# A change to a kernel

A Trainium2 kernel in Tile. Each change is traced through the code before it is run; then its result is given, and at the end why.

## The inputs

From the reference program:

~~~python
D_MODEL = 1024
BATCH = 1
SEQ = 512
DEPTH = 2
CHUNK = 64
N_MIXERS = 2
N_A_LAYERS = (DEPTH + 1) // 2
N_B_LAYERS = DEPTH // 2
PLE_DIM = 256
FFN_HIDDEN = 2816
ML_HEADS = 4
ML_DQK = D_MODEL // 4
ML_DV = D_MODEL // 2
ML_INNER = ML_HEADS * ML_DV
ML_QK = ML_HEADS * ML_DQK
ML_CONV = 4
ML_IN_COLS = 2 * ML_QK + 2 * ML_INNER + 2 * ML_HEADS
GM_BLOCK = 128
GM_GROUPS = 8
GM_WIDTH = 2 * D_MODEL
GM_GDIM = GM_WIDTH // GM_GROUPS
DN_ALPHA = (2.0 * DEPTH) ** 0.25
DN_BETA = (8.0 * DEPTH) ** -0.25
LN_EPS = 1e-5
kernel_name = 'hybrid_mlstm_gmlp_macaron_deepnorm'
_drawn_inputs = setup_inputs
def setup_inputs(seed: int = 0) -> dict:
    key = jax.random.key(seed)
    ks = jax.random.split(key, 32)
    nrm = lambda k, shape: jax.random.normal(k, shape, jnp.float32)
    D, F = D_MODEL, FFN_HIDDEN
    ml_b_in = 0.02 * nrm(ks[8], (N_A_LAYERS, ML_IN_COLS))
    ml_b_in = ml_b_in.at[:, -ML_HEADS:].add(jnp.linspace(3.0, 6.0, ML_HEADS, dtype=jnp.float32))
    return {
        'x': nrm(ks[0], (BATCH, SEQ, D)),
        'p': nrm(ks[1], (DEPTH, BATCH, SEQ, PLE_DIM)),
        'ln_g': 1.0 + 0.02 * nrm(ks[2], (DEPTH, 4, D)),
        'ln_b': 0.02 * nrm(ks[3], (DEPTH, 4, D)),
        'ffn1_wgu': nrm(ks[4], (DEPTH, D, 2 * F)) * D ** -0.5,
        'ffn1_wd': nrm(ks[5], (DEPTH, F, D)) * (F ** -0.5 * DN_BETA),
        'ffn2_wgu': nrm(ks[6], (DEPTH, D, 2 * F)) * D ** -0.5,
        'ffn2_wd': nrm(ks[7], (DEPTH, F, D)) * (F ** -0.5 * DN_BETA),
        'ml_w_in': nrm(ks[9], (N_A_LAYERS, D, ML_IN_COLS)) * D ** -0.5,
        'ml_b_in': ml_b_in,
        'ml_conv': nrm(ks[10], (N_A_LAYERS, ML_CONV, 2 * ML_QK)) * ML_CONV ** -0.5,
        'ml_norm_g': 1.0 + 0.02 * nrm(ks[11], (N_A_LAYERS, ML_INNER)),
        'ml_w_out': nrm(ks[12], (N_A_LAYERS, ML_INNER, D)) * (ML_INNER ** -0.5 * DN_BETA),
        'gm_w_in': nrm(ks[13], (N_B_LAYERS, D, 2 * GM_WIDTH)) * D ** -0.5,
        'gm_b_in': 0.02 * nrm(ks[14], (N_B_LAYERS, 2 * GM_WIDTH)),
        'gm_vn_g': 1.0 + 0.02 * nrm(ks[15], (N_B_LAYERS, GM_WIDTH)),
        'gm_vn_b': 0.02 * nrm(ks[16], (N_B_LAYERS, GM_WIDTH)),
        'gm_ws': nrm(ks[17], (N_B_LAYERS, GM_GROUPS, GM_BLOCK, GM_BLOCK)) * GM_BLOCK ** -0.5,
        'gm_bs': 1.0 + 0.02 * nrm(ks[18], (N_B_LAYERS, GM_GROUPS, GM_BLOCK)),
        'gm_w_out': nrm(ks[19], (N_B_LAYERS, GM_WIDTH, D)) * (GM_WIDTH ** -0.5 * DN_BETA),
        'ple_wp': nrm(ks[20], (DEPTH, PLE_DIM, D)) * (PLE_DIM ** -0.5 * DN_BETA),
        'ple_wg': nrm(ks[21], (DEPTH, D, D)) * D ** -0.5,
        'ple_bg': 0.02 * nrm(ks[22], (DEPTH, D)),
    }
def setup_inputs(seed=0):
    import zlib
    import numpy as np
    out = dict(_drawn_inputs(seed))
    spreads = {}
    factors = {'ml_norm_g': 23.067,
     'gm_b_in': 7.543,
     'gm_vn_g': 37.043,
     'gm_vn_b': 39.154,
     'gm_bs': 34.094,
     'ple_bg': 24.51}
    for name, (base, spread) in spreads.items():
        noise = np.random.default_rng([zlib.crc32(name.encode()), seed]).standard_normal(out[name].shape)
        drawn = base * np.exp(spread * noise) if base else spread * noise
        out[name] = __import__('jax').numpy.asarray(drawn.astype(out[name].dtype))
    for name, factor in factors.items():
        out[name] = (out[name] * factor).astype(out[name].dtype)
    return out
~~~

## The kernel

This version passes the check below.

~~~python
from collections import deque
from contextlib import ExitStack
import concourse.bass as bass
import concourse.tile as tile
from concourse import mybir
from concourse.masks import make_identity
from concourse._compat import with_exitstack
F32 = mybir.dt.float32
F32R = mybir.dt.float32r
AF = mybir.ActivationFunctionType
OP = mybir.AluOpType
PSUM = bass.MemoryType.PSUM
DRAM = bass.MemoryType.DRAM
P = 128
D = 1024
KB = D // P
SEQ = 512
TB = SEQ // P
DEPTH = 2
HID = 2816
HB = HID // P
HEADS = 4
DQK = 256
DV = 512
QK = HEADS * DQK
INNER = HEADS * DV
HV = DV // 2
CONV = 4
GW = 2 * D
GRP = 8
PLE = 256
ALPHA = (2.0 * DEPTH) ** 0.25
EPS = 1e-5
NEG = -1e30
RAW_BUFS = 3
W_BUFS = 6
class Weights:
    def __init__(self, nc, raw_pool, split_pool):
        self.nc, self.raw_pool = nc, raw_pool
        self.pools = {"main": split_pool, "rows": None}
        self.loads, self.order = [], []
        self.left, self.raws = [], []
        self.next_split = 0
        self.ready = deque()
        self.free = {"main": W_BUFS, "rows": 0, "none": 0}
        self.held = []
    def add(self, *loads, kind="main"):
        first = len(self.loads)
        self.loads.extend(ap for ap, _ in loads)
        self.left.extend(len(views) for _, views in loads)
        for i in range(len(loads[0][1])):
            self.order.extend((first + j, views[i], kind) for j, (_, views) in enumerate(loads))
    def load(self):
        j = len(self.raws)
        if j >= len(self.loads) or (j >= RAW_BUFS and self.left[j - RAW_BUFS]):
            return False
        ap = self.loads[j]
        _, a, b = ap.shape
        raw = self.raw_pool.tile([P, 2048], F32, name="wraw", tag="wraw")
        raw = raw[:, :a * b].rearrange("p (a b) -> p a b", a=a)
        parts = 2 if j == 0 else 1
        for i in range(parts):
            s = slice(i * a // parts, (i + 1) * a // parts)
            self.nc.sync.dma_start(raw[:, s], ap[:, s])
        self.raws.append(raw)
        return True
    def fill(self, most=1000, low=None):
        while most and self.next_split < len(self.order):
            j, view, kind = self.order[self.next_split]
            if not self.free[kind]:
                return
            while len(self.raws) <= j:
                self.load()
            raw = self.raws[j][view]
            shape = list(raw.shape)
            hi = self.pools[kind].tile(shape, F32R, name="whi", tag="whi")
            lo = self.pools[kind].tile(shape, F32R, name="wlo", tag="wlo")
            parts = 2 if self.next_split == 0 else 1
            for i in range(parts):
                s = slice(i * shape[1] // parts, (i + 1) * shape[1] // parts)
                self.nc.scalar.activation(hi[:, s], raw[:, s], AF.Copy)
                (low or self.nc.vector).tensor_sub(lo[:, s], raw[:, s], hi[:, s].bitcast(F32))
            self.ready.append((hi, lo))
            self.free[kind] -= 1
            self.next_split += 1
            self.left[j] -= 1
            most -= 1
            while self.load():
                pass
    def take(self):
        while not self.ready:
            self.refill()
        return self.ready.popleft()
    def release(self, n=1, kind="main", later=False, low=None):
        if later:
            self.held.extend([kind] * n)
        else:
            self.free[kind] += n
            self.fill(low=low)
    def refill(self, n=1):
        for kind in self.held[:n]:
            self.free[kind] += 1
        del self.held[:n]
        self.fill()
    def open_rows(self, pool, n):
        self.pools["rows"], self.free["rows"] = pool, n
@with_exitstack
def hybrid_trunk(ctx: ExitStack, tc, x, p, ln_g, ln_b, ffn1_wgu, ffn1_wd, ffn2_wgu, ffn2_wd,
                 ml_w_in, ml_b_in, ml_conv, ml_norm_g, ml_w_out,
                 gm_w_in, gm_b_in, gm_vn_g, gm_vn_b, gm_ws, gm_bs, gm_w_out,
                 ple_wp, ple_wg, ple_bg, out):
    nc = tc.nc
    ctx.enter_context(tc.manual_schedule())
    const = ctx.enter_context(tc.tile_pool(name="const", bufs=1))
    raw_pool = ctx.enter_context(tc.tile_pool(name="raw", bufs=RAW_BUFS))
    split_pool = ctx.enter_context(tc.tile_pool(name="split", bufs=W_BUFS))
    act = ctx.enter_context(tc.tile_pool(name="act", bufs=1))
    tmp = ctx.enter_context(tc.tile_pool(name="tmp", bufs=4))
    small = ctx.enter_context(tc.tile_pool(name="small", bufs=4))
    ps_up = ctx.enter_context(tc.tile_pool(name="ps_up", bufs=4, space=PSUM))
    ps_dn = ctx.enter_context(tc.tile_pool(name="ps_dn", bufs=4, space=PSUM))
    dram = ctx.enter_context(tc.tile_pool(name="dram", bufs=1, space=DRAM))
    mm = nc.tensor.matmul
    vec, sca, pool = nc.vector, nc.scalar, nc.gpsimd
    def mm3(ps, st, mv, start, stop):
        mm(ps, st[0], mv[0], start=start, stop=False)
        mm(ps, st[0], mv[1], start=False, stop=False)
        mm(ps, st[1], mv[0], start=False, stop=stop)
    def split(hi, lo, src):
        sca.activation(hi, src, AF.Copy)
        vec.tensor_sub(lo, src, hi.bitcast(F32))
    def up_bank(name):
        return ps_up.tile([P, 512], F32, name=name, tag="up")
    def dn_bank(name):
        return ps_dn.tile([P, 512], F32, name=name, tag="dn")
    def tmp_tile(name):
        return tmp.tile([P, 512], F32, name=name, tag="tmp")
    def row_ap(src, offset, n):
        return bass.AP(tensor=src.tensor, offset=src.offset + offset, ap=[[0, P], [1, n]])
    W = Weights(nc, raw_pool, split_pool)
    cols2 = [(slice(None), slice(None), slice(0, P)), (slice(None), slice(None), slice(P, 2 * P))]
    rows2 = [(slice(None), slice(0, 1)), (slice(None), slice(1, 2))]
    half4 = [(slice(None), slice(0, 2)), (slice(None), slice(2, 4))]
    def kp(w):
        return w.rearrange("(kb p) c -> p kb c", p=P)
    def w_cols(w, c0):
        return kp(w)[:, :, c0:c0 + 2 * P]
    def add_pairs(w, a0, b0):
        W.add((w_cols(w, a0), cols2), (w_cols(w, b0), cols2))
    def add_rows(w, kb, n, kind="main"):
        for k in range(kb, kb + n, 2):
            W.add((kp(w)[:, k:k + 2, :], rows2), kind=kind)
    def add_wide(w, c0, kind="main"):
        for k in (0, 4):
            W.add((kp(w)[:, k:k + 4, c0:c0 + 512], half4), kind=kind)
    FFN_CHUNKS = [2, 4, 4, 4, 4, 4]
    def ffn_weights(wgu, wd):
        at = 0
        for c, n in enumerate(FFN_CHUNKS):
            for b in range(n):
                if at in (0, HB - 1):
                    for c0 in (at * P, HID + at * P):
                        W.add((kp(wgu)[:, :, c0:c0 + P], [slice(None)]))
                elif at % 2:
                    add_pairs(wgu, at * P, HID + at * P)
                at += 1
                if b == 0 and c:
                    add_rows(wd, at - 1 - FFN_CHUNKS[c - 1], FFN_CHUNKS[c - 1], "rows")
        add_rows(wd, at - FFN_CHUNKS[-1], FFN_CHUNKS[-1], "rows")
    def ml_weights():
        win, wout = ml_w_in[0], ml_w_out[0]
        def o_w(h):
            add_rows(wout, 4 * h, 4)
        for h in range(HEADS):
            W.add((w_cols(win, h * DQK), cols2))
            W.add((w_cols(win, QK + h * DQK), cols2))
            add_wide(win, 2 * QK + h * DV)
            z0 = 2 * QK + INNER + h * DV
            W.add((w_cols(win, z0), cols2))
            W.add((w_cols(win, z0 + 2 * P), cols2))
            if h:
                o_w(h - 1)
        o_w(HEADS - 1)
    def gm_weights():
        win, wout = gm_w_in[0], gm_w_out[0]
        for c in range(4):
            add_wide(win, GW + c * 512)
        for b in range(16):
            if b in (0, 15):
                W.add((kp(win)[:, :, b * P:(b + 1) * P], [slice(None)]))
            elif b % 2:
                W.add((w_cols(win, b * P), cols2))
            if b and b % 4 == 0:
                add_rows(wout, b - 4, 4)
        add_rows(wout, 12, 4)
    def ple_weights(i):
        add_rows(ple_wp[i], 0, 2)
        add_wide(ple_wg[i], 0)
        add_wide(ple_wg[i], 512, "rows")
    ffn_weights(ffn1_wgu[0], ffn1_wd[0])
    ml_weights()
    ffn_weights(ffn2_wgu[0], ffn2_wd[0])
    ple_weights(0)
    ffn_weights(ffn1_wgu[1], ffn1_wd[1])
    gm_weights()
    ffn_weights(ffn2_wgu[1], ffn2_wd[1])
    ple_weights(1)
    xt = act.tile([P, TB, D], F32, name="xt")
    xh = act.tile([P, KB, SEQ], F32R, name="xh")
    xl = act.tile([P, KB, SEQ], F32R, name="xl")
    nc.sync.dma_start(xt[:, 0], x[0, 0:P, :])
    W.load()
    nc.sync.dma_start(xt[:, 1], x[0, P:2 * P, :])
    W.load()
    for t in (2, 3):
        nc.sync.dma_start(xt[:, t], x[0, t * P:(t + 1) * P, :])
    W.load()
    ident = const.tile([P, P], F32, name="ident")
    make_identity(nc, ident)
    eps_pow = const.tile([P, 1], F32, name="eps_pow")
    vec.memset(eps_pow, -0.5)
    def xs(kb, t0, t1):
        return xh[:, kb, t0:t1], xl[:, kb, t0:t1]
    def turn_x(t, bank=dn_bank, halves=(0, 1)):
        for g in halves:
            ps = bank("xps").rearrange("p (k c) -> p k c", k=4)
            for k in range(4):
                kb = 4 * g + k
                nc.tensor.transpose(ps[:, k], xt[:, t, kb * P:(kb + 1) * P], ident)
            dst = (slice(None), slice(4 * g, 4 * g + 4), slice(t * P, (t + 1) * P))
            sca.activation(xh[dst], ps, AF.Copy)
            vec.tensor_sub(xl[dst], ps, xh[dst].bitcast(F32))
    NCOL = 160
    cols = const.tile([P, NCOL], F32, name="cols")
    col_at = {}
    def load_columns():
        srcs = [("conv", ml_conv[0].rearrange("j (a c) -> (j a) c", c=P)),
                ("b_qk", ml_b_in[0, :2 * QK].rearrange("(a c) -> a c", c=P)),
                ("b_z", ml_b_in[0, 2 * QK + INNER:2 * QK + 2 * INNER].rearrange("(a c) -> a c", c=P)),
                ("norm_g", ml_norm_g[0].rearrange("(a c) -> a c", c=P)),
                ("b_u", gm_b_in[0, :GW].rearrange("(a c) -> a c", c=P)),
                ("vn_g", gm_vn_g[0].rearrange("(a c) -> a c", c=P)),
                ("vn_b", gm_vn_b[0].rearrange("(a c) -> a c", c=P))]
        at, tiles = 0, []
        for name, ap in srcs:
            col_at[name] = at
            n = ap.shape[0]
            done = 0
            while done < n:
                t, r = divmod(at, P)
                if t == len(tiles):
                    tiles.append(tmp.tile([P, P], F32, name=f"prow{t}", tag="pad", bufs=3))
                m = min(n - done, P - r)
                nc.gpsimd.dma_start(tiles[t][r:r + m], ap[done:done + m])
                done += m
                at += m
        assert at == NCOL
        def turn():
            ps = dn_bank("colps")
            for t, rows in enumerate(tiles):
                m = min(P, NCOL - t * P)
                nc.tensor.transpose(ps[:, t * P:t * P + m], rows[:m], ident[:m, :m])
            vec.tensor_copy(cols, ps[:, :NCOL])
        return turn
    G = 2 * HEADS
    gw = const.tile([P, KB, 2, G], F32R, name="gw")
    gbias = const.tile([2 * G, 1], F32, name="gbias")
    tri = const.tile([P, P], F32, name="tri")
    ones_r = const.tile([P, P], F32R, name="ones_r")
    all_ones = ones_r.bitcast(F32)
    def load_gates():
        o = 2 * QK + 2 * INNER
        graw = small.tile([P, KB, 8], F32, name="graw", bufs=1)
        nc.gpsimd.dma_start(graw, kp(ml_w_in[0])[:, :, o:])
        vec.memset(gbias, 0.0)
        nc.gpsimd.dma_start(gbias[:G], ml_b_in[0, o:].rearrange("(a c) -> a c", c=1))
        def finish():
            vec.tensor_copy(gw[:, :, 0], graw)
            vec.tensor_sub(gw[:, :, 1], graw, gw[:, :, 0].bitcast(F32))
        vec.memset(all_ones, 1.0)
        pool.affine_select(out=tri, in_=all_ones, pattern=[[1, P]], compare_op=OP.is_ge, fill=0.0, base=0,
                           channel_multiplier=-1)
        return finish
    def col(name, i):
        c = col_at[name] + i
        return cols[:, c:c + 1]
    class Norm:
        def __init__(self, layer, k, out=None):
            self.out, self.st = out, {}
            self.g_bc = act.tile([P, D], F32, name="g_bc", tag="g_bc")
            self.b_bc = act.tile([P, D], F32, name="b_bc", tag="b_bc")
            o = (layer * 4 + k) * D
            sca.dma_start(self.g_bc, row_ap(ln_g, o, D))
            sca.dma_start(self.b_bc, row_ap(ln_b, o, D))
        def stats(self, t, i, n):
            if i == 0:
                self.st[t] = small.tile([P, n, 6], F32, name="st", tag=f"st{n}")
            vec.bn_stats(self.st[t][:, i], xt[:, t, i * D // n:(i + 1) * D // n])
        def apply(self, t, shared=False):
            y = xt[:, t]
            mv = small.tile([P, 2], F32, name="mv", tag="mv")
            vec.bn_aggr(mv, self.st[t])
            rs = small.tile([P, 2], F32, name="rs", tag="rs")
            vec.tensor_scalar(rs[:, 0:1], mv[:, 1:2], EPS, None, op0=OP.add)
            pool.tensor_tensor(rs[:, 1:2], rs[:, 0:1], eps_pow, op=OP.pow)
            mean, rstd = mv[:, 0:1], rs[:, 1:2]
            halves = [slice(0, 512), slice(512, D)]
            if shared:
                c = halves.pop()
                vec.tensor_scalar(y[:, c], y[:, c], mean, rstd, op0=OP.subtract, op1=OP.mult)
                pool.tensor_mul(y[:, c], y[:, c], self.g_bc[:, c])
                pool.tensor_add(y[:, c], y[:, c], self.b_bc[:, c])
            for c in halves:
                vec.scalar_tensor_tensor(y[:, c], y[:, c], mean, self.g_bc[:, c], op0=OP.subtract, op1=OP.mult)
                vec.scalar_tensor_tensor(y[:, c], y[:, c], rstd, self.b_bc[:, c], op0=OP.mult, op1=OP.add)
                if self.out is not None:
                    nc.sync.dma_start(self.out[0, t * P:(t + 1) * P, c], y[:, c])
    def residual(t, half, ps, first):
        dst = xt[:, t, half * 512:(half + 1) * 512]
        if first:
            vec.scalar_tensor_tensor(dst, dst, ALPHA, ps, op0=OP.mult, op1=OP.add)
        else:
            vec.tensor_add(dst, dst, ps)
    hooks = []
    def run_hook():
        if hooks:
            hooks.pop(0)()
    def last_turn():
        turn_x(TB - 1, halves=(1,))
        W.refill(4)
    def set_hooks():
        hooks.extend([lambda: turn_x(TB - 2, halves=(0,)), lambda: turn_x(TB - 2, halves=(1,)),
                      lambda: turn_x(TB - 1, halves=(0,)), last_turn])
    def down(hs, first, norm=None, kind="main", low=None):
        n = len(hs)
        ws = []
        for t in range(TB):
            banks = [dn_bank("dps"), dn_bank("dps")]
            for k in range(n):
                if k == len(ws):
                    ws.append(W.take())
                if norm is not None and k in (1, 2) and t >= 2:
                    turn_x(t - 2, up_bank, (k - 1,))
                if norm is not None and k == 1 and t:
                    norm.apply(t - 1, True)
                st = [a[:, t * P:(t + 1) * P] for a in hs[k]]
                for half, ps in enumerate(banks):
                    mv = [a[:, 0, half * 512:(half + 1) * 512] for a in ws[k]]
                    mm3(ps, st, mv, k == 0, k == n - 1)
                if t == TB - 1:
                    if norm is None:
                        W.release(1, kind, low=low)
                    elif kind == "main":
                        W.release(later=k > 0, low=pool)
            for half, ps in enumerate(banks):
                residual(t, half, ps, first)
                if norm is not None:
                    norm.stats(t, half, 2)
        if norm is not None:
            norm.apply(TB - 1)
            set_hooks()
    def up(ps, w, t0=0, t1=SEQ, hooked=()):
        for kb in range(KB):
            if kb in hooked:
                run_hook()
            mm3(ps[:, t0:t1], [a[:, kb] for a in w], xs(kb, t0, t1), kb == 0, kb == KB - 1)
    HOOKS = ((), (0,4), (2, 6), ())
    def up_staged(n):
        banks = [up_bank("sup") for _ in range(n)]
        ws = []
        for ps in banks:
            ws.append(W.take())
            up(ps, ws[-1], 0, 256, HOOKS[len(ws) - 1])
        for _ in HOOKS[3]:
            run_hook()
        for ps, w in zip(banks, ws):
            up(ps, w, 256, SEQ)
        return banks
    def up_tokens(t, ws, ps, c=slice(0, 512), hook=None, release=None):
        for kb in range(KB):
            if kb // 2 == len(ws):
                ws.append(W.take())
            if kb == KB // 2 and hook is not None:
                hook()
            mm3(ps, xs(kb, t * P, (t + 1) * P), [a[:, kb % 2, c] for a in ws[kb // 2]], kb == 0, kb == KB - 1)
            if t == TB - 1 and kb % 2:
                (release or W.release)()
    def new_h(pool):
        return (pool.tile([P, SEQ], F32R, name="hh", tag="hh"), pool.tile([P, SEQ], F32R, name="hl", tag="hl"))
    def ffn(layer, k, prepare=None):
        with tc.tile_pool(name="hpool", bufs=5) as hpool, tc.tile_pool(name="rows", bufs=4) as rows:
            W.open_rows(rows, 4)
            if prepare is not None:
                prepare(hpool)
            banks = deque(up_staged(3))
            staged = len(banks)
            def project():
                if banks:
                    return banks.popleft()
                ps = up_bank("fps")
                up(ps, W.take())
                return ps
            pending = None
            for c, n in enumerate(FFN_CHUNKS):
                hs = []
                for b in range(n):
                    sg, hf = tmp_tile("sg"), tmp_tile("hf")
                    pg = project()
                    sca.activation(sg, pg, AF.Silu)
                    W.release()
                    pu = project()
                    vec.scalar_tensor_tensor(hf, sg, 0.5, pu, op0=OP.mult, op1=OP.mult)
                    h = new_h(hpool)
                    split(h[0], h[1], hf)
                    hs.append(h)
                    W.release()
                    run_hook()
                    if b == 0 and pending is not None:
                        down(pending, c == 1, kind="rows")
                pending = hs
                if c == 1:
                    norm = Norm(layer, k)
            down(pending, False, norm, kind="rows")
            W.open_rows(None, 0)
    def mlstm():
        b_in = ml_b_in
        with tc.tile_pool(name="ml", bufs=1) as mp:
            rows_d = dram.tile([HEADS, SEQ], F32, name="rows_d")
            reach = mp.tile([P, 4, TB, HEADS], F32, name="reach")
            floor = mp.tile([P, TB, HEADS], F32, name="floor")
            gt = mp.tile([P, 9, TB, HEADS], F32, name="gt")
            ig, lf, bc = (gt[:, i] for i in (0, 1, 2))
            gr = {}
            def flat(a):
                return a.rearrange("p a b -> p (a b)")
            def gate_products():
                ps = dn_bank("gps")
                for kb in range(KB):
                    st = gw[:, kb].rearrange("p e c -> p (e c)")
                    for e, part in enumerate(xs(kb, 0, SEQ)):
                        mm(ps[:2 * G], st, part, start=kb + e == 0, stop=kb + e == KB)
                g = tmp.tile([2 * G, SEQ], F32, name="grow", tag="pad", bufs=3)
                sca.activation(g, ps[:2 * G], AF.Identity, bias=gbias)
                gr["g"] = g
            def gate_logs():
                ps = dn_bank("gcol")[:, :TB * 2 * G].rearrange("p (t c) -> p t c", t=TB)
                for t in range(TB):
                    nc.tensor.transpose(ps[:, t], gr["g"][:, t * P:(t + 1) * P], ident[:2 * G, :2 * G])
                fg, e, z, z2, q = (gt[:, i] for i in range(4, 9))
                low = mp.tile([P, TB, G], F32, name="glow")
                vec.tensor_copy(low, ps[:, :, G:])
                vec.tensor_add(ig, ps[:, :, 0:HEADS], low[:, :, 0:HEADS])
                vec.tensor_add(fg, ps[:, :, HEADS:G], low[:, :, HEADS:])
                vec.scalar_tensor_tensor(e, fg, -1.0, fg, op0=OP.mult, op1=OP.max)
                sca.activation(e, e, AF.Exp, scale=-1.0)
                vec.tensor_scalar(z, e, 2.0, None, op0=OP.add)
                vec.reciprocal(z, z)
                vec.tensor_mul(z, z, e)
                vec.tensor_mul(z2, z, z)
                n = 8
                vec.tensor_scalar(q, z2, 1.0 / (2 * n + 1), None, op0=OP.mult)
                for i in range(n - 1, 0, -1):
                    vec.scalar_tensor_tensor(q, q, 1.0 / (2 * i + 1), z2, op0=OP.add, op1=OP.mult)
                vec.scalar_tensor_tensor(q, q, 1.0, z, op0=OP.add, op1=OP.mult)
                vec.tensor_scalar(fg, fg, 0.0, None, op0=OP.min)
                vec.scalar_tensor_tensor(lf, q, -2.0, fg, op0=OP.mult, op1=OP.add)
            def gate_sums():
                ps = dn_bank("gsum")
                n = TB * HEADS
                mm(ps[:, :n], tri, flat(lf), start=True, stop=True)
                mm(ps[:, n:2 * n], all_ones, flat(lf), start=True, stop=True)
                rows = [up_bank("irow"), up_bank("frow")]
                for src, dst in zip((ig, lf), rows):
                    for j in range(TB):
                        nc.tensor.transpose(dst[:HEADS, j * P:(j + 1) * P], src[:, j], ident)
                tot = gt[:, 3]
                vec.tensor_copy(flat(bc), ps[:, :n])
                vec.tensor_copy(flat(tot), ps[:, n:2 * n])
                m = tmp.tile([HEADS, SEQ], F32, name="mrow", tag="pad", bufs=3)
                irow = tmp.tile([HEADS, SEQ], F32, name="irow_s", tag="pad", bufs=3)
                sca.activation(irow, rows[0][:HEADS], AF.Copy)
                vec.tensor_tensor_scan(m, rows[1][:HEADS], irow, 0.0, op0=OP.add, op1=OP.max)
                gr["m"] = m
                vec.tensor_sub(reach[:, 0], ig, bc)
                vec.tensor_add(reach[:, 1], reach[:, 0], tot)
                vec.tensor_add(reach[:, 2, 0:2], reach[:, 1, 0:2], tot[:, 1:3])
                vec.tensor_add(reach[:, 3, 0:1], reach[:, 2, 0:1], tot[:, 2:3])
            def gate_rows():
                brow, mcol = up_bank("brow"), dn_bank("mcol")
                m = gr["m"]
                for j in range(TB):
                    nc.tensor.transpose(brow[:HEADS, j * P:(j + 1) * P], bc[:, j], ident)
                for j in range(TB):
                    nc.tensor.transpose(mcol[:, j * HEADS:(j + 1) * HEADS], m[:, j * P:(j + 1) * P],
                                        ident[:HEADS, :HEADS])
                r = tmp.tile([HEADS, SEQ], F32, name="rrow", tag="pad", bufs=3)
                vec.tensor_sub(r, brow[:HEADS], m)
                sca.dma_start(rows_d, r)
                sca.activation(flat(floor), mcol[:, :TB * HEADS], AF.Exp, scale=-1.0)
            def big(tag, dt, name):
                return mp.tile([P, 4, SEQ], dt, name=name, tag=tag)
            def project_qk(h):
                qh, ql = big("A", F32R, "qh"), big("B", F32R, "ql")
                def project():
                    ps = up_bank("qps")
                    up(ps, W.take())
                    return ps
                banks = deque()
                if h == 0:
                    banks.extend(up_staged(3))
                late = None
                for i in range(4):
                    ps = banks.popleft() if banks else project()
                    ch = (i // 2 * QK + h * DQK) // P + i % 2
                    pad = tmp.tile([P, SEQ + 4], F32, name="pad", tag="pad", bufs=3)
                    vec.memset(pad[:, 0:3], 0.0)
                    sca.activation(pad[:, 3:3 + SEQ], ps, AF.Identity, bias=col("b_qk", ch))
                    acc = tmp_tile("acc")
                    vec.tensor_scalar(acc, pad[:, 0:SEQ], col("conv", ch), None, op0=OP.mult)
                    for j in range(1, CONV):
                        vec.scalar_tensor_tensor(acc, pad[:, j:j + SEQ], col("conv", j * 16 + ch), acc,
                                                 op0=OP.mult, op1=OP.add)
                    if late is not None:
                        late()
                    def late(i=i, acc=acc):
                        sca.activation(acc, acc, AF.Silu)
                        split(qh[:, i], ql[:, i], acc)
                    W.release(low=pool)
                    if h == 0 and i == 1:
                        gate_products()
                        banks.append(project())
                    run_hook()
                    if h == 0 and i == 2:
                        gate_logs()
                late()
                return qh, ql
            def project_v(h, vb, between=()):
                ws = []
                vh = mp.tile([P, TB, DV + 2], F32R, name="vh", tag="vh")
                vl = mp.tile([P, TB, DV], F32R, name="vl", tag="vl")
                vec.memset(vh[:, :, HV:HV + 2].bitcast(F32), 1.0)
                for t in range(TB):
                    ps = dn_bank("vps")
                    up_tokens(t, ws, ps, release=lambda: None)
                    vf = tmp_tile("vf")
                    vec.tensor_add(vf, ps, vb)
                    split(vh[:, t, :HV], vl[:, t, :HV], vf[:, :HV])
                    split(vh[:, t, HV + 2:], vl[:, t, HV:], vf[:, HV:])
                    if t < len(between) and between[t]:
                        between[t]()
                return vh, vl
            def project_z(h, sz, i):
                ps = up_bank("zps")
                up(ps, W.take())
                sca.activation(sz[:, i], ps, AF.Sigmoid, bias=col("b_z", h * 4 + i))
                vec.tensor_scalar(sz[:, i], sz[:, i], col("norm_g", h * 4 + i), None, op0=OP.mult)
                W.release(later=i < 2, low=pool)
            def row_tile():
                return mp.tile([P, SEQ], F32, name="rbc", tag="rbc")
            def load_row(rt, h):
                sca.dma_start(rt, bass.AP(tensor=rows_d.tensor, offset=rows_d.offset + h * SEQ,
                                                ap=[[0, P], [1, SEQ]]))
            def scores(h, qk, rt):
                qh, ql = qk
                res = []
                for j in range(TB):
                    n = SEQ - j * P
                    ps = (dn_bank if j % 2 else up_bank)("sps")
                    s = slice(j * P, (j + 1) * P)
                    for e in range(2):
                        mm3(ps[:, :n], (qh[:, 2 + e, s], ql[:, 2 + e, s]),
                            (qh[:, e, j * P:], ql[:, e, j * P:]), e == 0, e == 1)
                    ex = tmp.tile([P, n], F32, name="ex", tag="pad", bufs=3)
                    pool.affine_select(out=ex[:, :P], in_=rt[:, s], pattern=[[1, P]], compare_op=OP.is_ge,
                                       fill=NEG, base=0, channel_multiplier=-1)
                    for d in range(TB - j):
                        src = ex[:, :P] if d == 0 else rt[:, (j + d) * P:(j + d + 1) * P]
                        sca.activation(ex[:, d * P:(d + 1) * P], src, AF.Exp, bias=reach[:, d, j, h:h + 1])
                    sf = tmp_tile("sf")
                    vec.scalar_tensor_tensor(sf[:, :n], ps[:, :n], DQK ** -0.5, ex, op0=OP.mult, op1=OP.mult)
                    sh = mp.tile([P, n], F32R, name="sh", tag=f"sh{j}")
                    sl = mp.tile([P, n], F32R, name="sl", tag=f"sl{j}")
                    split(sh, sl, sf[:, :n])
                    res.append((sh, sl))
                return res
            def mix(h, ss, v):
                vh, vl = v
                hn = big("A", F32, "hn")
                for t in reversed(range(TB)):
                    bank = up_bank if t >= 2 else dn_bank
                    pa, pb = bank("nps"), bank("nps")
                    for j in range(t + 1):
                        s = slice((t - j) * P, (t - j + 1) * P)
                        sh, sl = ss[j]
                        first, last = j == 0, j == t
                        mm(pa[:, :HV + 2], sh[:, s], vh[:, j, :HV + 2], start=first, stop=False)
                        mm(pa[:, :HV], sh[:, s], vl[:, j, :HV], start=False, stop=False)
                        mm(pa[:, :HV + 2], sl[:, s], vh[:, j, :HV + 2], start=False, stop=last)
                        mm(pb[:, :HV], sh[:, s], vh[:, j, HV + 2:], start=first, stop=False)
                        mm(pb[:, :HV], sh[:, s], vl[:, j, HV:], start=False, stop=False)
                        mm(pb[:, :HV], sl[:, s], vh[:, j, HV + 2:], start=False, stop=last)
                    r = small.tile([P, 6], F32, name="hr", tag="hr")
                    den = pa[:, HV:HV + 1]
                    st = small.tile([P, 2, 6], F32, name="hst", tag="st")
                    vec.bn_stats(st[:, 0], pa[:, :HV])
                    vec.tensor_scalar(r[:, 0:1], den, -1.0, floor[:, t, h:h + 1], op0=OP.mult, op1=OP.max)
                    vec.tensor_max(r[:, 0:1], r[:, 0:1], den)
                    vec.bn_stats(st[:, 1], pb[:, :HV])
                    vec.reciprocal(r[:, 1:2], r[:, 0:1])
                    vec.tensor_mul(r[:, 2:3], r[:, 1:2], r[:, 1:2])
                    mv = small.tile([P, 2], F32, name="hmv", tag="mv")
                    vec.bn_aggr(mv, st)
                    vec.tensor_scalar(r[:, 3:4], mv[:, 1:2], r[:, 2:3], EPS, op0=OP.mult, op1=OP.add)
                    pool.tensor_tensor(r[:, 4:5], r[:, 3:4], eps_pow, op=OP.pow)
                    vec.tensor_mul(r[:, 5:6], r[:, 4:5], r[:, 1:2])
                    for e, ps in enumerate((pa, pb)):
                        vec.tensor_scalar(hn[:, t, e * HV:(e + 1) * HV], ps[:, :HV], mv[:, 0:1], r[:, 5:6],
                                          op0=OP.subtract, op1=OP.mult)
                return hn
            def gate_turn(h, hn, sz):
                hh, hl = big("hh", F32R, "hh"), big("hl", F32R, "hl")
                for t in range(TB):
                    ps = (dn_bank if t % 2 else up_bank)("hps").rearrange("p (k c) -> p k c", k=4)
                    for i in range(4):
                        nc.tensor.transpose(ps[:, i], hn[:, t, i * P:(i + 1) * P], ident)
                    s = slice(t * P, (t + 1) * P)
                    hf = tmp_tile("hzf").rearrange("p (k c) -> p k c", k=4)
                    vec.tensor_mul(hf, ps, sz[:, :, s])
                    split(hh[:, :, s], hl[:, :, s], hf)
                return [(hh[:, i], hl[:, i]) for i in range(4)]
            prev = None
            for h in range(HEADS):
                vb = mp.tile([P, DV], F32, name="vb", tag="sh0")
                sca.dma_start(vb, row_ap(b_in, 2 * QK + h * DV, DV))
                if h:
                    rt = row_tile()
                    load_row(rt, h)
                qk = project_qk(h)
                if h == 0:
                    rt = row_tile()
                    v = project_v(h, vb, (None, gate_sums, lambda: (gate_rows(), load_row(rt, h))))
                else:
                    v = project_v(h, vb)
                W.release()
                ss = scores(h, qk, rt)
                sz = big("B", F32, "sz")
                W.release()
                W.release(2, later=True)
                for i in range(2):
                    project_z(h, sz, i)
                hn = mix(h, ss, v)
                W.refill(4)
                for i in range(2, 4):
                    project_z(h, sz, i)
                if prev is not None:
                    down(prev, h == 1, low=pool)
                else:
                    norm = Norm(0, 1)
                prev = gate_turn(h, hn, sz)
            down(prev, False, norm)
    def gmlp():
        with tc.tile_pool(name="gm", bufs=1) as mp, tc.tile_pool(name="ghpool", bufs=4) as hpool:
            vf = mp.tile([P, TB, GW], F32, name="gvf")
            wsp = mp.tile([P, GRP, 2, P], F32R, name="wsp")
            wsh, wsl = wsp[:, :, 0], wsp[:, :, 1]
            wsts = [hpool.tile([P, 4, P], F32, name="wst", tag="hh") for _ in range(2)]
            for a in range(2):
                sca.dma_start(wsts[a], gm_ws[0, 4 * a:4 * a + 4].rearrange("g t s -> t g s"))
            def spatial_weights():
                rsum = act.tile([P, GRP, P], F32, name="rsum", tag="g_bc")
                bsb = act.tile([P, GRP, P], F32, name="bsb", tag="b_bc")
                sca.dma_start(bsb.rearrange("p g c -> p (g c)"), row_ap(gm_bs, 0, GRP * P))
                for a in range(2):
                    wst = wsts[a]
                    ps = up_bank("wsps").rearrange("p (k c) -> p k c", k=4)
                    for k in range(4):
                        nc.tensor.transpose(ps[:, k], wst[:, k], ident)
                    s = slice(4 * a, 4 * a + 4)
                    sca.activation(wsh[:, s], ps, AF.Copy)
                    vec.tensor_sub(wsl[:, s], ps, wsh[:, s].bitcast(F32))
                vec.memset(wsh[64:128, :, 0:64].bitcast(F32), 0.0)
                vec.memset(wsl[64:128, :, 0:64].bitcast(F32), 0.0)
                return rsum, bsb
            def spatial_sums(rsum):
                for a in range(2):
                    s = slice(4 * a, 4 * a + 4)
                    ps = up_bank("rsps")
                    mm(ps, ones_r, wsh[:, s], start=True, stop=False)
                    mm(ps, ones_r, wsl[:, s], start=False, stop=True)
                    vec.tensor_copy(rsum[:, s].rearrange("p g c -> p (g c)"), ps)
            st = mp.tile([P, TB, 4, 6], F32, name="gst")
            for c in range(4):
                ws = []
                vb = tmp.tile([P, 512], F32, name="gvb", tag="tmp")
                sca.dma_start(vb, row_ap(gm_b_in, GW + c * 512, 512))
                for t in range(TB):
                    if t:
                        run_hook()
                    ps = dn_bank("gvps")
                    up_tokens(t, ws, ps, hook=run_hook if t else None)
                    dst = vf[:, t, c * 512:(c + 1) * 512]
                    vec.tensor_add(dst, ps, vb)
                    sca.activation(dst, dst, AF.Gelu)
                    vec.bn_stats(st[:, t, c], dst)
                    if c == 3:
                        mv = small.tile([P, 2], F32, name="gmv", tag="mv")
                        vec.bn_aggr(mv, st[:, t])
                        rs = small.tile([P, 2], F32, name="grs", tag="rs")
                        vec.tensor_scalar(rs[:, 0:1], mv[:, 1:2], EPS, None, op0=OP.add)
                        pool.tensor_tensor(rs[:, 1:2], rs[:, 0:1], eps_pow, op=OP.pow)
                        vec.tensor_scalar(vf[:, t], vf[:, t], mv[:, 0:1], rs[:, 1:2], op0=OP.subtract, op1=OP.mult)
                if c == 1:
                    rsum, bsb = spatial_weights()
                if c == 2:
                    spatial_sums(rsum)
            def gate_u(b):
                ps = up_bank("gups")
                up(ps, W.take())
                uf = tmp.tile([P, SEQ], F32, name="guf", tag="pad", bufs=3)
                sca.activation(uf, ps, AF.Gelu, bias=col("b_u", b))
                return uf
            def split_v(b):
                if b % 2:
                    vh, vl = (tmp.tile([P, TB, P], F32R, name="gv", tag="tmp") for _ in range(2))
                else:
                    vh = mp.tile([P, TB, P], F32R, name="gvh", tag="gvh")
                    vl = mp.tile([P, TB, P], F32R, name="gvl", tag="gvl")
                split(vh, vl, vf[:, :, b * P:(b + 1) * P])
                return vh, vl
            def spatial(b, v):
                vh, vl = v
                g = b // 2
                bank = dn_bank if b in (1, 3, 15) else up_bank
                banks = [bank("sps").rearrange("p (t e c) -> p t e c", t=2, e=2) for _ in range(2)]
                for t in range(TB):
                    ps = banks[t // 2][:, t % 2]
                    mm(ps, vh[:, t], wsp[:, g], start=True, stop=False)
                    mm(ps[:, 1], vl[:, t], wsh[:, g], start=False, stop=True)
                add = mp.tile([P, P], F32, name="gadd", tag="gadd", bufs=2)
                vec.scalar_tensor_tensor(add, rsum[:, g], col("vn_b", b), bsb[:, g], op0=OP.mult, op1=OP.add)
                s = tmp_tile("gs")
                for e, ps in enumerate(banks):
                    dst = s[:, e * 256:(e + 1) * 256].rearrange("p (t c) -> p t c", t=2)
                    vec.scalar_tensor_tensor(dst, ps[:, :, 0], col("vn_g", b), add[:, None, :].to_broadcast([P, 2, P]),
                                             op0=OP.mult, op1=OP.add)
                    vec.scalar_tensor_tensor(dst, ps[:, :, 1], col("vn_g", b), dst, op0=OP.mult, op1=OP.add)
                if b + 2 < 16:
                    vs.append(split_v(b + 2))
                return s
            def gated(s, uf):
                vec.tensor_mul(s, s, uf)
                h = new_h(hpool)
                split(h[0], h[1], s)
                return h
            vs = deque([split_v(0), split_v(1)])
            us, ss, hs = deque(), deque(), []
            for b in range(2):
                us.append(gate_u(b))
                W.release(low=pool)
            for b in range(16):
                if b in (0, 14):
                    ss.extend(spatial(i, vs.popleft()) for i in (b, b + 1))
                elif b not in (1, 15):
                    ss.append(spatial(b, vs.popleft()))
                ahead = 0 < b < 15
                if ahead:
                    us.append(gate_u(b + 1))
                hs.append(gated(ss.popleft(), us.popleft()))
                if ahead:
                    W.release(low=pool)
                if b % 4 == 3:
                    down(hs, b == 3, Norm(1, 1) if b == 15 else None)
                    hs = []
    def ffn_ple(i, last):
        with tc.tile_pool(name="ple", bufs=1) as ple_pool:
            ph = ple_pool.tile([P, 2, SEQ], F32R, name="ph")
            pl = ple_pool.tile([P, 2, SEQ], F32R, name="pl")
            def turn_p(hpool):
                pts = [hpool.tile([P, 2, PLE], F32, name="pt", tag="hh") for _ in range(2)]
                for e, pt in enumerate(pts):
                    sca.dma_start(pt, p[i, 0, e * 256:(e + 1) * 256].rearrange("(t p) c -> p t c", p=P))
                def turn():
                    for k in range(2):
                        ps = dn_bank("ptp")
                        for t in range(TB):
                            nc.tensor.transpose(ps[:, t * P:(t + 1) * P], pts[t // 2][:, t % 2, k * P:(k + 1) * P],
                                                ident)
                        sca.activation(ph[:, k], ps, AF.Copy)
                        vec.tensor_sub(pl[:, k], ps, ph[:, k].bitcast(F32))
                hooks.append(turn)
            ffn(i, 2, turn_p)
            with tc.tile_pool(name="ple2", bufs=1) as mp, tc.tile_pool(name="rows", bufs=4) as rows:
                W.open_rows(rows, 4)
                bg = mp.tile([P, D], F32, name="bgb")
                sca.dma_start(bg, row_ap(ple_bg, i * D, D))
                pw = mp.tile([P, TB, D], F32, name="pw")
                ws = [W.take(), W.take()]
                for t in range(TB):
                    for half in range(2):
                        ps = up_bank("pwp")
                        for k in range(2):
                            s = slice(t * P, (t + 1) * P)
                            mm3(ps, (ph[:, k, s], pl[:, k, s]), [a[:, 0, half * 512:(half + 1) * 512] for a in ws[k]],
                                k == 0, k == 1)
                        sca.activation(pw[:, t, half * 512:(half + 1) * 512], ps, AF.Copy)
                    run_hook()
                W.release(2)
                while hooks:
                    run_hook()
                norm = Norm(i, 3, out if last else None)
                ws = [[], []]
                def release():
                    W.release(later=bool(W.held) or last, low=pool)
                    if not W.held:
                        W.held.append("none")
                for t in range(TB):
                    n = 4 if t == TB - 1 else 2
                    m = D // n
                    for e in range(n):
                        half, c = e * m // 512, slice(e * m, (e + 1) * m)
                        ps = dn_bank("gps")[:, :m]
                        turn = (lambda: turn_x(t - 2, up_bank, (e,))) if e < 2 <= t and not last else None
                        up_tokens(t, ws[half], ps, slice(e * m % 512, e * m % 512 + m), turn,
                                  release if (e + 1) * m == 512 else lambda: None)
                        g = tmp_tile("pg")[:, :m]
                        vec.tensor_add(g, ps, bg[:, c])
                        sca.activation(g, g, AF.Sigmoid)
                        vec.tensor_mul(g, g, pw[:, t, c])
                        vec.scalar_tensor_tensor(xt[:, t, c], xt[:, t, c], ALPHA, g, op0=OP.mult, op1=OP.add)
                        norm.stats(t, e, n)
                    norm.apply(t, t < 3 and not last)
                W.open_rows(None, 0)
                if not last:
                    set_hooks()
    turn_x(0)
    W.fill(1)
    turn_x(1)
    W.fill(1)
    hooks.extend([lambda: turn_x(2), lambda: turn_x(3), W.fill, load_columns(), load_gates()])
    ffn(0, 0)
    mlstm()
    ffn_ple(0, False)
    ffn(1, 0)
    gmlp()
    ffn_ple(1, True)
_INS = ['x', 'p', 'ln_g', 'ln_b', 'ffn1_wgu', 'ffn1_wd', 'ffn2_wgu', 'ffn2_wd',
        'ml_w_in', 'ml_b_in', 'ml_conv', 'ml_norm_g', 'ml_w_out',
        'gm_w_in', 'gm_b_in', 'gm_vn_g', 'gm_vn_b', 'gm_ws', 'gm_bs', 'gm_w_out',
        'ple_wp', 'ple_wg', 'ple_bg']
def kernel(**inputs):
    import numpy as _np
    import concourse.bacc as _bacc
    import concourse.tile as _tile
    from concourse import mybir as _mybir
    from concourse.bass_utils import run_bass_kernel_spmd as _run
    nc = _bacc.Bacc("TRN2", target_bir_lowering=False, num_devices=1)
    arrays, args = {}, []
    for name in _INS:
        a = _np.ascontiguousarray(inputs[name])
        arrays[f"in_{name}_dram"] = a
        args.append(nc.dram_tensor(f"in_{name}_dram", a.shape, _mybir.dt.from_np(a.dtype), kind="ExternalInput").ap())
    args.append(nc.dram_tensor("out_0_dram", (1, SEQ, D), F32, kind="ExternalOutput").ap())
    with _tile.TileContext(nc) as tc:
        hybrid_trunk(tc, *args)
    r = _run(nc, [arrays], core_ids=[0])
    return r.results[0]["out_0_dram"]
~~~

## The check

Each version is built for the chip and then run in the instruction-level simulator with its race detector on. The run must end, and the outputs must be finite and agree with the reference within bounds. A version can fail by a data race, a semaphore race, a deadlock, NaN or inf, wrong values, a read of memory that it has not written, or a refusal by the build. The simulator fills memory that was never written with NaN and refuses most reads of bytes that still belong to an earlier tile. Tile gives a tile its slot at its first write; tiles of one tag take their slots in the order in which the code first writes them, while other ready work may be reordered; a deadlock over slots is found when the kernel is built.

## Change 1, to the kernel above

~~~diff
--- before.py
+++ after.py
@@ -310,6 +310,8 @@
                 vec.tensor_scalar(y[:, c], y[:, c], mean, rstd, op0=OP.subtract, op1=OP.mult)
                 pool.tensor_mul(y[:, c], y[:, c], self.g_bc[:, c])
                 pool.tensor_add(y[:, c], y[:, c], self.b_bc[:, c])
+                if self.out is not None:
+                    nc.sync.dma_start(self.out[0, t * P:(t + 1) * P, c], y[:, c])
             for c in halves:
                 vec.scalar_tensor_tensor(y[:, c], y[:, c], mean, self.g_bc[:, c], op0=OP.subtract, op1=OP.mult)
                 vec.scalar_tensor_tensor(y[:, c], y[:, c], rstd, self.b_bc[:, c], op0=OP.mult, op1=OP.add)
@@ -819,7 +821,7 @@
                     for e in range(n):
                         half, c = e * m // 512, slice(e * m, (e + 1) * m)
                         ps = dn_bank("gps")[:, :m]
-                        turn = (lambda: turn_x(t - 2, up_bank, (e,))) if e < 2 <= t and not last else None
+                        turn = (lambda: turn_x(t - 1, up_bank)) if half and 0 < t < 3 and not last else None
                         up_tokens(t, ws[half], ps, slice(e * m % 512, e * m % 512 + m), turn,
                                   release if (e + 1) * m == 512 else lambda: None)
                         g = tmp_tile("pg")[:, :m]
@@ -828,7 +830,7 @@
                         vec.tensor_mul(g, g, pw[:, t, c])
                         vec.scalar_tensor_tensor(xt[:, t, c], xt[:, t, c], ALPHA, g, op0=OP.mult, op1=OP.add)
                         norm.stats(t, e, n)
-                    norm.apply(t, t < 3 and not last)
+                    norm.apply(t, t < 3)
                 W.open_rows(None, 0)
                 if not last:
                     set_hooks()
~~~

### Trace

1. The diff, hunk by hunk.
   - Hunk 1 adds `nc.sync.dma_start(self.out[0, t * P:(t + 1) * P, c], y[:, c])` to the `shared` branch of `Norm.apply`. It touches `xt`, the DRAM output and the sync queue.
   - Hunk 2 replaces the turn in `ffn_ple`. It was one half of block t-2 for e in 0, 1 at t = 2, 3. It becomes both halves of block t-1 when `half and 0 < t < 3`, layer 0 only. It touches `xh`, `xl` and the `up` PSUM tag.
   - Hunk 3 makes `norm.apply(t, t < 3)` shared for the last layer too.

2. Output coverage. In the last layer, t = 0, 1, 2 take `shared=True`. `c = halves.pop()` gives slice(512, 1024), which is written by vec `tensor_scalar`, pool `tensor_mul` and pool `tensor_add`, then sent by the new DMA. The loop then runs over [slice(0, 512)] and sends that. For t = 3, `shared` is False and the loop sends both halves. That makes 8 transfers of [128, 512], each output element once. Without hunk 1, hunk 3 would leave columns 512..1023 of three blocks unwritten, so the two belong together.

3. Does the new DMA read before the pool finishes? It is written after `pool.tensor_add(y[:, c], ...)`, and Tile records the read after write on `xt` and emits the wait. Nothing writes `xt[:, t]` after `apply(t)` in the last layer. The vec writes that follow go to columns 0..511, bytes that this DMA does not read.

4. Who else passes through the branch with `out` set? `down` calls `norm.apply(t - 1, True)`, but its norms come from `Norm(layer, k)`, `Norm(0, 1)` or `Norm(1, 1)`, whose `out` is None. Only `Norm(i, 3, out if last else None)` for i = 1 sends. No intermediate value reaches the output.

5. Operands on the pool: `y`, `g_bc` and `b_bc` are all SBUF F32 [128, 512], so the PSUM ban does not apply. `rs[:, 1:2]` comes from the pool `pow` written before the vec `tensor_scalar` that reads it. The vec instruction waits on the pool, and the pool multiply waits on vec. The pool's earlier work needs nothing later from vec, so there is no ring. Shared ports can delay one engine, which costs time only. The arithmetic is ((y-mean)*rstd)*g+b in fp32, the same formula with another rounding order.

6. The turn, by hand for layer 0.
   - t = 0: none.
   - t = 1, n = 2: e = 0 has half = 0, none. e = 1 has m = 512 and half = 1, so `turn_x(0, up_bank)` runs at kb = 4.
   - t = 2: e = 1 runs `turn_x(1, up_bank)`.
   - t = 3, n = 4: the bound `t < 3` excludes it.
   - `set_hooks()` still turns blocks 2 and 3.

   Each block is turned once. The lambda reads t when called inside the same `up_tokens`, so late binding has no effect.

7. Is `xt[:, t-1]` normalised at that point? `norm.apply(0, True)` is written at the end of t = 0, before the turn at t = 1. Likewise `apply(1)` comes before t = 2. The transposes over columns 512..1023 read what the pool wrote, and Tile tracks that dependence.

8. Are the old `xh`, `xl` still needed? `turn_x(0)` overwrites tokens 0..127. Their readers are `up_tokens(0, ...)` for both halves, complete in program order at t = 0. The open group at t = 1 reads tokens 128..255, and at t = 2 it reads 256..383 while 128..255 are overwritten. The ranges do not meet, and the matmul reads of the earlier block precede the writes as a tracked write after read.

9. PSUM. The open accumulation is in `dn_bank("gps")`. The turn takes two `up` tiles of the four. Does a transpose clear the group's written bits? The Trainium skill's page on PSUM limits `first_mm` clearing to the bank that holds the output, and `up` and `dn` tiles are different banks. Each `up` tile is freed by the scalar copy and the vec subtraction inside `turn_x`. The previous holders are the `pwp` tiles, read out by `sca.activation(pw...)`.

10. Can the engines wait in a ring at the turn? PE waits for `apply(t-1)`, which needs gate sums of t-1 already issued. The e = 0 work on vec for block t needs from PE only its own finished bank. The second half of the group follows the transposes on PE, and no instruction issued earlier on vec, scalar or pool needs it. Weights in `ws[1]` were taken at t = 0, and the releases still happen only at `t == TB - 1`, so the split slots and `W.held` are unchanged.

11. The next reader: `ffn(1, 0)` starts with `up_staged(3)` over tokens 0..255, blocks 0 and 1, both turned earlier. Tokens 256..511 are read after all four `set_hooks` entries: HOOKS gives two in the second bank and two in the third. That is unchanged.

12. Weighing. No fault was found on any path. The riskiest new access is the overwrite of `xh`/`xl` for block t-1 inside block t's group, closed by `xs(kb, t * P, (t + 1) * P)` reading only block t. The next is the DMA of the pool-written half, closed by its place after `pool.tensor_add`. The forecast is that the version passes.

Verdict before the run: it passes the check (chance of passing: 96 in 100).

### Result

The version passed the check.

## Why change 1 passed

A near version produced NaN or inf:

~~~text
output 0 (1, 512, 1024): relative error nan (under 2e-2 is asked for); farthest at (0, 0, 512): nan for -0.46642643213272095; 196608 of 524288 elements are not finite
~~~

From that version to this one:

~~~diff
--- before.py
+++ after.py
@@ -311,4 +311,6 @@
                 pool.tensor_mul(y[:, c], y[:, c], self.g_bc[:, c])
                 pool.tensor_add(y[:, c], y[:, c], self.b_bc[:, c])
+                if self.out is not None:
+                    nc.sync.dma_start(self.out[0, t * P:(t + 1) * P, c], y[:, c])
             for c in halves:
                 vec.scalar_tensor_tensor(y[:, c], y[:, c], mean, self.g_bc[:, c], op0=OP.subtract, op1=OP.mult)
@@ -820,5 +822,5 @@
                         half, c = e * m // 512, slice(e * m, (e + 1) * m)
                         ps = dn_bank("gps")[:, :m]
-                        turn = (lambda: turn_x(t - 2, up_bank, (e,))) if e < 2 <= t and not last else None
+                        turn = (lambda: turn_x(t - 1, up_bank)) if half and 0 < t < 3 and not last else None
                         up_tokens(t, ws[half], ps, slice(e * m % 512, e * m % 512 + m), turn,
                                   release if (e + 1) * m == 512 else lambda: None)
~~~

The easiest place to break is output coverage. With `norm.apply(t, t < 3)`, blocks 0, 1 and 2 of the last layer enter the shared branch. There `c = halves.pop()` removes columns 512..1023 from the list, so the loop `for c in halves` sends only columns 0..511. The added `nc.sync.dma_start(self.out[0, t * P:(t + 1) * P, c], y[:, c])` after `pool.tensor_add` sends the popped half. Tile orders it behind the pool write.

The near version already passed `t < 3` but lacked that line. Its message fits exactly: 3 blocks × 128 rows × 512 columns = 196608 elements not finite, and the one printed is at (0, 0, 512), the first popped column. The rule comes from the check: memory never written holds NaN. The code shows which output bytes no DMA wrote.

The moved turn bears no part in that message. It is sound because `norm.apply(t - 1, ...)` is written before it, and the open group reads only `xs(kb, t * P, (t + 1) * P)` while block t-1 of `xh` and `xl` is overwritten. The simulator pass says nothing about the chip; a chip run is not run.

The trace in hindsight. The forecast was right. Step 2 decided it: it counted 8 transfers of [128, 512] and said that without the new DMA columns 512..1023 of three blocks would stay unwritten, which the near version's 196608 elements confirm. Recounted: the turns run at t = 1 and t = 2 only, `HOOKS` gives two hooks in the second bank and two in the third, and the two pairs of `up` tiles follow `pwp` tiles. The pass also bears out steps 8 to 10 on the moved turn, for the simulator only. No step rested on left-out lines.

To carry over. When a flag sends part of the work through a branch that pops its slice from a loop's list, check that every side effect of the loop, the output DMA included, is repeated in the branch, and count the output elements covered.
